# A change to a kernel

A Trainium2 kernel in Tile. Each change is traced through the code before it is run; then its result is given, and at the end why.

## The inputs

From the reference program:

~~~python
D_MODEL = 2048
BATCH = 1
SEQ = 256
DEPTH = 1
DEC_BATCH = 8
DEC_SEQ = 8
PAST_LEN = 2048
PAGE_SIZE = 128
N_META = 16
D_HALF = D_MODEL // 2
DK_A = 128
DV_A = 128
H_A = D_HALF // DV_A
H_B = 4
DV_B = D_HALF // H_B
DK_B = DV_B // 2
ALPHA_RANK = 16
GATE_TEMP = 16.0
D_MIX = H_A * DV_A + H_B * DV_B
D_FF = 5632
CHUNK = 64
EPS = 1e-6
PROJ_WIDTHS = (H_A * DK_A, H_A * DK_A, H_A * DV_A, H_A * DV_A,
               H_B * DK_B, H_B * DK_B, H_B * DV_B, H_B * DV_B, ALPHA_RANK)
D_IN_PROJ = sum(PROJ_WIDTHS)
SPLIT_IDX = [int(v) for v in np.cumsum(PROJ_WIDTHS)[:-1]]
kernel_name = "hymba_hgrn2_gla_macaron_step"
_drawn_inputs = setup_inputs
def setup_inputs(seed: int = 0) -> dict:
    key = jax.random.key(seed)
    ks = jax.random.split(key, 24)
    nrm = lambda k, shape, s: jax.random.normal(k, shape, jnp.float32) * s
    gain = lambda k, shape: 1.0 + nrm(k, shape, 0.02)
    return {
        "x_prompt": nrm(ks[0], (BATCH, SEQ, D_MODEL), 1.0),
        "x_sample": nrm(ks[1], (DEC_BATCH, DEC_SEQ, D_MODEL), 1.0),
        "state_hgrn": nrm(ks[2], (DEPTH, DEC_BATCH, H_A, DK_A, DV_A), 0.5),
        "state_gla": nrm(ks[3], (DEPTH, DEC_BATCH, H_B, DK_B, DV_B), 0.5),
        "meta_tokens": nrm(ks[4], (N_META, D_MODEL), 1.0),
        "lb_logits": nrm(ks[5], (DEPTH + 1, H_A * DK_A), 0.5),
        "ffn1_norm": gain(ks[6], (DEPTH, D_MODEL)),
        "w_ffn1_in": nrm(ks[7], (DEPTH, D_MODEL, 2 * D_FF), D_MODEL ** -0.5),
        "w_ffn1_out": nrm(ks[8], (DEPTH, D_FF, D_MODEL), D_FF ** -0.5),
        "mix_norm": gain(ks[9], (DEPTH, D_MODEL)),
        "w_in": nrm(ks[10], (DEPTH, D_MODEL, D_IN_PROJ), D_MODEL ** -0.5),
        "w_alpha_up": nrm(ks[11], (DEPTH, ALPHA_RANK, H_B * DK_B), ALPHA_RANK ** -0.5),
        "b_alpha": nrm(ks[12], (DEPTH, H_B * DK_B), 0.1),
        "gnorm_a": gain(ks[13], (DEPTH, H_A * DV_A)),
        "gnorm_b": gain(ks[14], (DEPTH, H_B * DV_B)),
        "w_out": nrm(ks[15], (DEPTH, D_MIX, D_MODEL), D_MIX ** -0.5),
        "ffn2_norm": gain(ks[16], (DEPTH, D_MODEL)),
        "w_ffn2_in": nrm(ks[17], (DEPTH, D_MODEL, 2 * D_FF), D_MODEL ** -0.5),
        "w_ffn2_out": nrm(ks[18], (DEPTH, D_FF, D_MODEL), D_FF ** -0.5),
        "final_norm": gain(ks[19], (D_MODEL,)),
    }
def setup_inputs(seed=0):
    import zlib
    import numpy as np
    out = dict(_drawn_inputs(seed))
    spreads = {}
    factors = {'ffn1_norm': 4.801,
     'gnorm_a': 7.553,
     'gnorm_b': 7.755,
     'ffn2_norm': 8.0,
     'final_norm': 2.907}
    for name, (base, spread) in spreads.items():
        noise = np.random.default_rng([zlib.crc32(name.encode()), seed]).standard_normal(out[name].shape)
        drawn = base * np.exp(spread * noise) if base else spread * noise
        out[name] = __import__('jax').numpy.asarray(drawn.astype(out[name].dtype))
    for name, factor in factors.items():
        out[name] = (out[name] * factor).astype(out[name].dtype)
    return out
~~~

## The kernel

This version passes the check below.

~~~python
from contextlib import ExitStack
import concourse.bass as bass
import concourse.tile as tile
from concourse import mybir
F32 = mybir.dt.float32
F32R = mybir.dt.float32r
AF = mybir.ActivationFunctionType
ALU = mybir.AluOpType
AX = mybir.AxisListType
PSUM = bass.MemoryType.PSUM
P = 128
D = 2048
KT = D // P
SEQ = 256
NB = 8
NS = 64
META = 16
NO = SEQ + NS
NT = NO + META
FF = 5632
FT = FF // P
FG = 4
FPG = FT // FG
HA = 8
HB = 4
EPS = 1e-6
QSCALE = 128 ** -0.5
GATE_TEMP = 16.0
LEVELS = (1, 2, 4, 8, 16)
UNIT = 1024
HEADS = [("a", 0), ("a", 1), ("b", 0), ("b", 1), ("b", 2), ("b", 3),
         ("a", 2), ("a", 3), ("a", 4), ("a", 5), ("a", 6), ("a", 7)]
def head_ktiles(kind, i):
    return [i] if kind == "a" else [HA + 2 * i, HA + 2 * i + 1]
WOUT_ORDER = [k for hd in HEADS for k in head_ktiles(*hd)]
PASSES = [WOUT_ORDER[4 * i:4 * i + 4] for i in range(4)]
C_ID = 0
C_MASK = 128
C_SEL = C_MASK + 192
C_NEGK = C_SEL + 32
C_NEGV = C_NEGK + 1
C_SEQ = C_NEGV + 1
C_ALL = C_SEQ + 4
V_N1, V_NM, V_N2, V_NF = 0, 16, 32, 48
V_GA = 64
V_GB = 72
V_LB = 80
V_BA = 96
V_ALL = 100
def hybrid_step(tc, xT, w1i, w1o, win, wal, wup, wou, w2i, w2o, vec, cst_in, s0a, s0b,
                y, spa, spb, ssa, ssb):
    nc = tc.nc
    ctx = ExitStack()
    with ctx:
        cst = ctx.enter_context(tc.tile_pool(name="cst", bufs=1))
        rawp = ctx.enter_context(tc.tile_pool(name="rawp", bufs=3))
        whp = ctx.enter_context(tc.tile_pool(name="whp", bufs=3))
        wlp = ctx.enter_context(tc.tile_pool(name="wlp", bufs=3))
        tmp = ctx.enter_context(tc.tile_pool(name="tmp", bufs=2))
        psm = ctx.enter_context(tc.tile_pool(name="psm", bufs=1, space=PSUM))
        h = cst.tile([P, KT, NT], F32, name="h")
        uh = cst.tile([P, KT, NT], F32R, name="uh")
        ul = cst.tile([P, KT, NT], F32R, name="ul")
        v = cst.tile([P, V_ALL], F32, name="v")
        con = cst.tile([P, C_ALL], F32, name="con")
        ones = cst.tile([P, 3, P], F32, name="ones")
        eps = cst.tile([P, 1], F32, name="eps")
        R = cst.tile([P, NT], F32, name="R")
        acc = cst.tile([P, NT], F32, name="acc")
        nc.sync.dma_start(v, vec)
        for k in range(KT):
            nc.sync.dma_start(h[:, k], xT[:, k])
        nc.gpsimd.memset(ones[:, 0], 1.0 / D)
        nc.gpsimd.memset(ones[:, 1], 1.0 / 128)
        nc.gpsimd.memset(ones[:, 2], 1.0 / 256)
        nc.gpsimd.memset(eps, EPS)
        def bank(tag, name, bufs):
            return psm.tile([P, 512], F32, tag=tag, name=name, bufs=bufs)
        def mmbank(name):
            return bank("mm", name, 3)
        def stage(src, cols, name):
            r = rawp.tile([P, UNIT], F32, tag="raw", name="r" + name)
            nc.sync.dma_start(r[:, :cols], src)
            a = whp.tile([P, UNIT], F32R, tag="wh", name="a" + name)
            nc.scalar.copy(a[:, :cols], r[:, :cols])
            b = wlp.tile([P, UNIT], F32R, tag="wl", name="b" + name)
            nc.vector.tensor_tensor(out=b[:, :cols], in0=r[:, :cols], in1=a[:, :cols].bitcast(F32),
                                    op=ALU.subtract)
            return a, b
        def mm3(ps, units, xs):
            n = len(xs)
            k = 0
            for a, b, j0, kt in units:
                for j in range(j0, j0 + kt):
                    s = slice(j * P, (j + 1) * P)
                    xh, xl = xs[k]
                    nc.tensor.matmul(ps, a[:, s], xh, start=(k == 0), stop=False)
                    nc.tensor.matmul(ps, a[:, s], xl, start=False, stop=False)
                    nc.tensor.matmul(ps, b[:, s], xh, start=False, stop=(k == n - 1))
                    k += 1
            assert k == n
        def proj(src, n, name):
            units = [(*stage(src[:, q * UNIT:(q + 1) * UNIT], UNIT, f"{name}_{q}"), 0, 8) for q in range(2)]
            ps = mmbank("p" + name)[:, :n]
            mm3(ps, units, [(uh[:, k, :n], ul[:, k, :n]) for k in range(KT)])
            return ps
        def split(dst_h, dst_l, src):
            nc.scalar.copy(dst_h, src)
            nc.vector.tensor_tensor(out=dst_l, in0=src, in1=dst_h.bitcast(F32), op=ALU.subtract)
        def sumsq(k, n):
            sq = tmp.tile([P, NT], F32, tag="t0", name="sq")
            nc.scalar.activation(sq[:, :n], h[:, k, :n], AF.Square)
            if k == 0:
                nc.vector.tensor_copy(acc[:, :n], sq[:, :n])
            else:
                nc.vector.tensor_tensor(out=acc[:, :n], in0=acc[:, :n], in1=sq[:, :n], op=ALU.add)
        def normsplit(k, n, voff):
            u = tmp.tile([P, NT], F32, tag="t1", name="u")
            nc.vector.tensor_scalar(u[:, :n], h[:, k, :n], v[:, voff + k:voff + k + 1], None, op0=ALU.mult)
            split(uh[:, k, :n], ul[:, k, :n], u[:, :n])
        def rsq(dst, src, n):
            t = tmp.tile([P, NT], F32, tag="t2", name="lnv")
            nc.scalar.activation(t[:, :n], src, AF.Ln, bias=eps)
            nc.scalar.activation(dst, t[:, :n], AF.Exp, scale=-0.5)
        def rstd(n):
            ps = mmbank("pr")[:, :n]
            nc.tensor.matmul(ps, ones[:, 0], acc[:, :n], start=True, stop=True)
            rsq(R[:, :n], ps, n)
        def ffn(tagn, wi, wo, n, after):
            with tc.tile_pool(name="hid" + tagn, bufs=2) as hidp:
                hid = {}
                def gin(g):
                    hh = hidp.tile([P, FPG, n], F32R, tag="hh", name="hh")
                    hl = hidp.tile([P, FPG, n], F32R, tag="hl", name="hl")
                    hid[g] = (hh, hl)
                    for j in range(FPG):
                        m = (g * FPG + j) * 2
                        pg = proj(wi[m], n, f"{tagn}g{m}")
                        pu = proj(wi[m + 1], n, f"{tagn}u{m}")
                        gs = tmp.tile([P, NT], F32, tag="t0", name="gs")[:, :n]
                        sg = tmp.tile([P, NT], F32, tag="t1", name="sg")[:, :n]
                        us = tmp.tile([P, NT], F32, tag="t2", name="us")[:, :n]
                        nc.vector.tensor_tensor(out=gs, in0=pg, in1=R[:, :n], op=ALU.mult)
                        nc.scalar.activation(sg, gs, AF.Sigmoid)
                        nc.vector.tensor_tensor(out=us, in0=pu, in1=R[:, :n], op=ALU.mult)
                        nc.vector.tensor_tensor(out=gs, in0=gs, in1=sg, op=ALU.mult)
                        nc.vector.tensor_tensor(out=us, in0=us, in1=gs, op=ALU.mult)
                        split(hh[:, j], hl[:, j], us)
                def gout(g):
                    hh, hl = hid[g]
                    for m in range(KT):
                        src = wo[g * KT + m]
                        units = [(*stage(src[:, :768], 768, f"{tagn}o{g}_{m}a"), 0, 6),
                                 (*stage(src[:, 768:], 640, f"{tagn}o{g}_{m}b"), 0, 5)]
                        ps = mmbank("po")[:, :n]
                        mm3(ps, units, [(hh[:, j], hl[:, j]) for j in range(FPG)])
                        nc.vector.scalar_tensor_tensor(out=h[:, m, :n], in0=ps, scalar=0.5, in1=h[:, m, :n],
                                                       op0=ALU.mult, op1=ALU.add)
                        if g == FG - 1:
                            after(m)
                for g in range(FG):
                    gin(g)
                    if g:
                        gout(g - 1)
                gout(FG - 1)
        def enter(voff, n):
            def f(k):
                normsplit(k, n, voff)
                sumsq(k, n)
            return f
        e1 = enter(V_N1, NT)
        for k in range(KT):
            e1(k)
        rstd(NT)
        nc.sync.dma_start(con, cst_in)
        ffn("f1", w1i, w1o, NT, enter(V_NM, NT))
        rstd(NT)
        with ExitStack() as mx:
            one = mx.enter_context(tc.tile_pool(name="mone", bufs=1))
            two = mx.enter_context(tc.tile_pool(name="mtwo", bufs=2))
            ident = con[:, C_ID:C_ID + P]
            lbt = one.tile([P, 5, HA], F32, name="lbt")
            l0 = v[:, V_LB:V_LB + HA]
            l1 = v[:, V_LB + HA:V_LB + 2 * HA]
            mxl, e0, e1_, lb, om = (lbt[:, i] for i in range(5))
            nc.vector.tensor_tensor(out=mxl, in0=l0, in1=l1, op=ALU.max)
            nc.vector.tensor_tensor(out=e0, in0=l0, in1=mxl, op=ALU.subtract)
            nc.vector.tensor_tensor(out=e1_, in0=l1, in1=mxl, op=ALU.subtract)
            nc.scalar.activation(e0, e0, AF.Exp)
            nc.scalar.activation(e1_, e1_, AF.Exp)
            nc.vector.tensor_tensor(out=e1_, in0=e0, in1=e1_, op=ALU.add)
            nc.vector.reciprocal(e1_, e1_)
            nc.vector.tensor_tensor(out=lb, in0=e0, in1=e1_, op=ALU.mult)
            nc.vector.tensor_scalar(om, lb, -1.0, 1.0, op0=ALU.mult, op1=ALU.add)
            at = [one.tile([P, 2, P], F32, name=f"at{i}") for i in range(2)]
            ats = [one.tile([NS, NS], F32, name=f"ats{i}") for i in range(2)]
            for t in at + ats:
                nc.gpsimd.memset(t, 0.0)
            wup_sb = one.tile([32, 512], F32, name="wup_sb")
            nc.sync.dma_start(wup_sb[0:16], wup)
            nc.sync.dma_start(wup_sb[16:32], wup)
            wal_r = rawp.tile([P, UNIT], F32, tag="raw", name="wal_r")[:, :256].rearrange("p (k c) -> p k c", k=KT)
            nc.sync.dma_start(wal_r, wal)
            wal_s = whp.tile([P, UNIT], F32R, tag="wh", name="wal_s")[:, :512].rearrange("p (k c) -> p k c", k=KT)
            nc.scalar.copy(wal_s[:, :, 0:16], wal_r)
            nc.vector.tensor_tensor(out=wal_s[:, :, 16:32], in0=wal_r, in1=wal_s[:, :, 0:16].bitcast(F32),
                                    op=ALU.subtract)
            pal = mmbank("pal")[0:32, :NT]
            for k in range(KT):
                nc.tensor.matmul(pal, wal_s[:, k], uh[:, k], start=(k == 0), stop=False)
                nc.tensor.matmul(pal, wal_s[:, k], ul[:, k], start=False, stop=(k == KT - 1))
            al = one.tile([32, NT], F32, name="al")
            nc.vector.tensor_tensor(out=al, in0=pal, in1=R[0:32], op=ALU.mult)
            def scbank(name):
                return bank("sc", name, 3)
            def chain(hd, q, k, g):
                def lev(name, n):
                    return one.tile([P, n], F32, tag=name, name=name,
                                    bufs=2 if name in ("Q128", "T8", "T128") else 1)
                q1 = lev("Q1", NO)
                nc.vector.tensor_tensor(out=q1, in0=q, in1=g[:, :NO], op=ALU.mult)
                Q = {0: q, 1: q1}
                K = {0: k, 1: k}
                T = {1: g}
                b = 1
                while b < 128:
                    nq = NO if b < 8 else SEQ
                    nk = NT if b < 16 else SEQ
                    qn = lev(f"Q{2 * b}", nq)
                    kn = lev(f"K{2 * b}", nk)
                    def halves(a, n, b=b):
                        w = a[:, :n].rearrange("p (c s t) -> p c s t", s=2, t=b)
                        return w[:, :, 0], w[:, :, 1]
                    ql, qr = halves(Q[b], nq)
                    dl, dr = halves(qn, nq)
                    Tb = T[b].rearrange("p (c s) -> p c s", s=2)
                    tl, tr = Tb[:, :, 0], Tb[:, :, 1]
                    cq, ck = nq // (2 * b), nk // (2 * b)
                    nc.vector.tensor_tensor(out=dr, in0=qr, op=ALU.mult,
                                            in1=tl[:, :cq].unsqueeze(2).broadcast_to([P, cq, b]))
                    nc.vector.tensor_copy(dl, ql)
                    kl, kr = halves(K[b], nk)
                    dl, dr = halves(kn, nk)
                    nc.vector.tensor_tensor(out=dl, in0=kl, op=ALU.mult,
                                            in1=tr[:, :ck].unsqueeze(2).broadcast_to([P, ck, b]))
                    nc.vector.tensor_copy(dr, kr)
                    nt = (NT if b < 4 else (NT if b == 4 else SEQ)) // (2 * b)
                    tn = lev(f"T{2 * b}", nt if nt % 2 == 0 else nt + 1)
                    nc.vector.tensor_tensor(out=tn[:, :nt], in0=tl[:, :nt], in1=tr[:, :nt], op=ALU.mult)
                    T[2 * b] = tn
                    Q[2 * b] = qn
                    K[2 * b] = kn
                    b *= 2
                return Q, K, T
            def scan(n, hd, Q, K, T, vs, gates, otiles):
                kind, hi = hd
                ndv = len(vs)
                dv = P * ndv
                A1 = scbank("A1")
                A2 = scbank("A2")
                lv = (0,) + LEVELS
                for i, b in enumerate(lv):
                    for c in range(2):
                        for g in range(4):
                            s = slice(128 * c + 32 * g, 128 * c + 32 * g + 32)
                            nc.tensor.matmul(A1[32 * g:32 * g + 32, 192 * c + 32 * i:192 * c + 32 * i + 32],
                                             K[b][:, s], Q[b][:, s], start=True, stop=True)
                for i, b in enumerate(lv[:4]):
                    for g in range(2):
                        s = slice(SEQ + 32 * g, SEQ + 32 * g + 32)
                        nc.tensor.matmul(A1[32 * g:32 * g + 32, 384 + 32 * i:384 + 32 * i + 32],
                                         K[b][:, s], Q[b][:, s], start=True, stop=True)
                for c in range(2):
                    for o in (0, 64):
                        ks = slice(128 * c + o, 128 * c + o + 32)
                        qs = slice(128 * c + o + 32, 128 * c + o + 64)
                        nc.tensor.matmul(A2[o:o + 32, 32 * c:32 * c + 32], K[32][:, ks], Q[32][:, qs],
                                         start=True, stop=True)
                for c in range(2):
                    nc.tensor.matmul(A2[0:64, 64 + 64 * c:128 + 64 * c], K[64][:, 128 * c:128 * c + 64],
                                     Q[64][:, 128 * c + 64:128 * c + 128], start=True, stop=True)
                A = at[n % 2]
                As = ats[n % 2]
                am = two.tile([P, 512], F32, tag="am", name="am", bufs=1)
                mk = con[:, C_MASK:C_MASK + 192]
                nc.vector.tensor_tensor(out=am[:, :384].rearrange("p (c m) -> p c m", c=2), op=ALU.mult,
                                        in0=A1[:, :384].rearrange("p (c m) -> p c m", c=2),
                                        in1=mk.unsqueeze(1).broadcast_to([P, 2, 192]))
                nc.vector.tensor_tensor(out=am[0:64, 384:], in0=A1[0:64, 384:], in1=mk[0:64, :128], op=ALU.mult)
                ac = two.tile([P, 2, 32], F32, tag="ac", name="ac", bufs=1)
                nc.vector.tensor_reduce(out=ac, in_=am[:, :384].rearrange("p (c l t) -> p c t l", c=2, l=6),
                                        axis=AX.X, op=ALU.add)
                for g in range(4):
                    r = slice(32 * g, 32 * g + 32)
                    nc.vector.tensor_copy(A[r, :, r], ac[r])
                for g in range(2):
                    r = slice(32 * g, 32 * g + 32)
                    nc.vector.tensor_reduce(out=As[r, r], in_=am[r, 384:].rearrange("p (l t) -> p t l", l=4),
                                            axis=AX.X, op=ALU.add)
                nc.scalar.copy(A[0:32, :, 32:64], A2[0:32, 0:64].rearrange("p (c t) -> p c t", c=2))
                nc.scalar.copy(A[64:96, :, 96:128], A2[64:96, 0:64].rearrange("p (c t) -> p c t", c=2))
                nc.scalar.copy(A[0:64, :, 64:128], A2[0:64, 64:192].rearrange("p (c t) -> p c t", c=2))
                yield
                ktok = two.tile([P, 3, P], F32, tag="ktok", name="ktok", bufs=1)
                vtok = two.tile([P, 3, 256], F32, tag="vtok", name="vtok", bufs=1)
                def totok(dst, srcs):
                    tp = scbank("tp")
                    for i, sr in enumerate(srcs):
                        w = sr.shape[-1]
                        nc.tensor.transpose(tp[:w, i * P:i * P + P], sr, ident)
                    nc.scalar.copy(dst[:, 0:2], tp[:, 0:256].rearrange("p (c k) -> p c k", c=2))
                    nc.scalar.copy(dst[0:80, 2], tp[0:80, 256:384])
                totok(ktok, [K[128][:, 0:128], K[128][:, 128:256], K[16][:, SEQ:NT]])
                for d in range(ndv):
                    totok(vtok[:, :, d * P:d * P + P], [vs[d][:, 0:128], vs[d][:, 128:256], vs[d][:, SEQ:NT]])
                def stacked(src, neg, tag):
                    rp = two.tile([P, 2, 4, 32], F32, tag="rp", name="rp", bufs=1)
                    nc.scalar.copy(rp, src[:, SEQ:NO].rearrange("p (w t) -> p w t", w=2).unsqueeze(2)
                                   .broadcast_to([P, 2, 4, 32]))
                    tp = scbank("tq")
                    for w in range(2):
                        nc.tensor.transpose(tp[:, w * P:w * P + P], rp[:, w].rearrange("p r t -> p (r t)"), ident)
                    hi_ = two.tile([P, 256], F32R, tag="hi_", name="hi_", bufs=1)
                    nc.scalar.copy(hi_, tp[:, :256])
                    o = two.tile([P, 256], F32R, tag=tag, name=tag, bufs=1)
                    nc.vector.scalar_tensor_tensor(out=o, in0=hi_.bitcast(F32), scalar=con[:, neg:neg + 1],
                                                   in1=tp[:, :256], op0=ALU.mult, op1=ALU.add)
                    return o
                kst = stacked(K[8], C_NEGK, "kst")
                vex = {}
                for d in range(ndv):
                    vst = stacked(vs[d], C_NEGV, "vst")
                    for w in range(2):
                        vx = two.tile([P, 4, P], F32R, tag="vx", name="vx", bufs=4)
                        for j in range(4):
                            nc.vector.tensor_scalar(vx[:, j], vst[:, w * P:w * P + P].bitcast(F32),
                                                    con[:, C_SEQ + j:C_SEQ + j + 1], None, op0=ALU.mult)
                        vex[w, d] = vx
                s0 = []
                if kind == "a":
                    st = two.tile([P, NB, P], F32, tag="s0", name="s0", bufs=3)
                    nc.sync.dma_start(st, s0a[hi])
                    s0 = [st[:, 0:4], st[:, 4:8]]
                else:
                    for w in range(2):
                        st = two.tile([P, 4, 256], F32, tag="s0", name="s0", bufs=3)
                        nc.sync.dma_start(st, s0b[hi, w])
                        s0.append(st)
                X = scbank("X")
                for w in range(2):
                    for g in range(4):
                        nc.tensor.matmul(X[32 * g:32 * g + 32, w * dv:w * dv + dv],
                                         Q[8][:, SEQ + 32 * w:SEQ + 32 * w + 32], s0[w][:, g], start=True, stop=True)
                xs = two.tile([P, 512], F32, tag="am", name="xs", bufs=1)
                nc.scalar.copy(xs[:, :2 * dv], X[:, :2 * dv])
                S = []
                for c, kk, vv in ((0, ktok[64:80, 2], vtok[64:80, 2, :dv]),
                                  (1, ktok[:, 0], vtok[:, 0, :dv]), (2, ktok[:, 1], vtok[:, 1, :dv])):
                    kv = scbank("kv")[:, :dv]
                    nc.tensor.matmul(kv, kk, vv, start=True, stop=True)
                    sn = two.tile([P, 256], F32, tag=f"S{c}", name=f"S{c}", bufs=1)[:, :dv]
                    if c == 0:
                        nc.scalar.copy(sn, kv)
                    else:
                        nc.vector.scalar_tensor_tensor(out=sn, in0=S[-1], scalar=T[128][:, c - 1:c], in1=kv,
                                                       op0=ALU.mult, op1=ALU.add)
                    S.append(sn)
                nc.sync.dma_start((spa if kind == "a" else spb)[:, hi], S[2])
                yield
                op = []
                for d in range(ndv):
                    o = bank("o", "o", 2)[:, :NO]
                    dd = slice(d * P, d * P + P)
                    for c in range(2):
                        r = slice(128 * c, 128 * c + 128)
                        nc.tensor.matmul(o[:, r], vtok[:, c, dd], A[:, c], start=True, stop=False)
                        nc.tensor.matmul(o[:, r], S[c][:, dd], Q[128][:, r], start=False, stop=True)
                    nc.tensor.matmul(o[:, SEQ:NO], vtok[0:64, 2, dd], As, start=True, stop=False)
                    for w in range(2):
                        nc.tensor.matmul(o[:, SEQ + 32 * w:SEQ + 32 * w + 32], xs[:, w * dv + d * P:w * dv + d * P + P],
                                         con[:, C_SEL:C_SEL + 32], start=False, stop=(w == 1))
                    op.append(o)
                sqs = []
                for d in range(ndv):
                    sq = tmp.tile([P, NO], F32, tag="osq", name="osq")
                    nc.scalar.activation(sq, op[d], AF.Square)
                    sqs.append(sq)
                for w in range(2):
                    for d in range(ndv):
                        pp = scbank("pp")
                        nc.tensor.matmul(pp, kst[:, w * P:w * P + P], vex[w, d].rearrange("p j v -> p (j v)"),
                                         start=True, stop=True)
                        for j in range(4):
                            sl = s0[w][:, j, d * P:d * P + P]
                            nc.vector.scalar_tensor_tensor(out=sl, in0=sl,
                                                           scalar=T[8][:, 32 + 4 * w + j:33 + 4 * w + j],
                                                           in1=pp[:, j * P:j * P + P], op0=ALU.mult, op1=ALU.add)
                if kind == "a":
                    nc.sync.dma_start(ssa[hi], st)
                else:
                    for w in range(2):
                        nc.sync.dma_start(ssb[hi, w], s0[w])
                yield
                pms = scbank("pms")[:, :NO]
                for d in range(ndv):
                    nc.tensor.matmul(pms, ones[:, ndv], sqs[d], start=(d == 0), stop=(d == ndv - 1))
                rs = tmp.tile([P, NT], F32, tag="t1", name="rs")[:, :NO]
                rsq(rs, pms, NO)
                for d in range(ndv):
                    on = tmp.tile([P, NT], F32, tag="t0", name="on")[:, :NO]
                    nc.vector.tensor_tensor(out=on, in0=op[d], in1=rs, op=ALU.mult)
                    kt = head_ktiles(kind, hi)[d]
                    nc.vector.scalar_tensor_tensor(out=on, in0=on, scalar=v[:, V_GA + kt:V_GA + kt + 1], in1=gates[d],
                                                   op0=ALU.mult, op1=ALU.mult)
                    oh, ol = otiles[d]
                    split(oh, ol, on)
                yield
            queue = []
            def advance():
                for _ in range(2 if len(queue) > 1 else 1):
                    if queue:
                        try:
                            next(queue[0])
                        except StopIteration:
                            queue.pop(0)
            mt = [0]
            def mtile(n, name):
                ps = proj(win[mt[0]], n, name)
                mt[0] += 1
                return ps
            otile = {}
            def gate(name):
                ps = mtile(NO, name)
                gs = tmp.tile([P, NT], F32, tag="t0", name="gsx")[:, :NO]
                sg = tmp.tile([P, NT], F32, tag="t1", name="sgx")[:, :NO]
                nc.vector.tensor_tensor(out=gs, in0=ps, in1=R[:, :NO], op=ALU.mult)
                nc.scalar.activation(sg, gs, AF.Sigmoid)
                return gs, sg
            def vtile(name, i):
                ps = mtile(NT, name)
                t = two.tile([P, NT], F32, tag=f"v{i}", name="vt", bufs=1)
                nc.vector.tensor_tensor(out=t, in0=ps, in1=R, op=ALU.mult)
                return t
            def gatetile(name, i):
                gs, sg = gate(name)
                t = two.tile([P, NO], F32, tag=f"g{i}", name="gt", bufs=2)
                nc.vector.tensor_tensor(out=t, in0=gs, in1=sg, op=ALU.mult)
                return t
            def head(n, hd):
                kind, hi = hd
                nm = f"{kind}{hi}"
                if kind == "a":
                    ps = mtile(NT, nm + "f")
                    advance()
                    q = one.tile([P, NO], F32, tag="Q0", name="q")
                    k = one.tile([P, NT], F32, tag="K0", name="k")
                    g = one.tile([P, NT], F32, tag="T1", name="g")
                    fs = tmp.tile([P, NT], F32, tag="t0", name="fs")
                    nc.vector.tensor_tensor(out=fs, in0=ps, in1=R, op=ALU.mult)
                    nc.scalar.activation(fs, fs, AF.Sigmoid)
                    nc.vector.tensor_scalar(g, fs, om[:, hi:hi + 1], lb[:, hi:hi + 1], op0=ALU.mult, op1=ALU.add)
                    nc.vector.tensor_scalar(k, g, -1.0, 1.0, op0=ALU.mult, op1=ALU.add)
                    gs, sg = gate(nm + "q")
                    advance()
                    nc.vector.scalar_tensor_tensor(out=q, in0=gs, scalar=QSCALE, in1=sg, op0=ALU.mult, op1=ALU.mult)
                else:
                    advance()
                    q = one.tile([P, NO], F32, tag="Q0", name="q")
                    k = one.tile([P, NT], F32, tag="K0", name="k")
                    g = one.tile([P, NT], F32, tag="T1", name="g")
                    pz = scbank("pz")[:, :NT]
                    nc.tensor.matmul(pz, wup_sb[:, hi * P:hi * P + P], al, start=True, stop=True)
                    yv = tmp.tile([P, NT], F32, tag="t0", name="yv")
                    nc.scalar.activation(yv, pz, AF.Identity, bias=v[:, V_BA + hi:V_BA + hi + 1])
                    ab = tmp.tile([P, NT], F32, tag="t1", name="ab")
                    nc.scalar.activation(ab, yv, AF.Abs)
                    nc.scalar.activation(ab, ab, AF.Exp, scale=-1.0)
                    nc.scalar.activation(ab, ab, AF.Ln, bias=1.0)
                    nc.vector.scalar_tensor_tensor(out=ab, in0=yv, scalar=0.0, in1=ab, op0=ALU.min, op1=ALU.subtract)
                    nc.scalar.activation(g, ab, AF.Exp, scale=1.0 / GATE_TEMP)
                    ps = mtile(NO, nm + "q")
                    nc.vector.scalar_tensor_tensor(out=q, in0=ps, scalar=QSCALE, in1=R[:, :NO], op0=ALU.mult,
                                                   op1=ALU.mult)
                    ps = mtile(NT, nm + "k")
                    advance()
                    nc.vector.tensor_tensor(out=k, in0=ps, in1=R, op=ALU.mult)
                QKT = chain(hd, q, k, g)
                vs = []
                for d in range(len(head_ktiles(*hd))):
                    vs.append(vtile(f"{nm}v{d}", d))
                    advance()
                gts = []
                for d in range(len(vs)):
                    gts.append(gatetile(f"{nm}g{d}", d))
                    advance()
                ots = []
                for kt in head_ktiles(*hd):
                    oh = two.tile([P, NO], F32R, tag="oh", name="oh", bufs=8)
                    ol = two.tile([P, NO], F32R, tag="ol", name="ol", bufs=8)
                    otile[kt] = (oh, ol)
                    ots.append((oh, ol))
                queue.append(scan(n, hd, *QKT, vs, gts, ots))
            def outpass(i, after=None):
                xs = [otile[kt] for kt in PASSES[i]]
                for m in range(0, KT, 2):
                    a, b = stage(wou[i, m // 2], UNIT, f"w{i}_{m}")
                    for j in range(2):
                        ps = mmbank("pw")[:, :NO]
                        mm3(ps, [(a, b, 4 * j, 4)], xs)
                        nc.vector.tensor_tensor(out=h[:, m + j, :NO], in0=h[:, m + j, :NO], in1=ps, op=ALU.add)
                        if after:
                            after(m + j)
                    if m % 4 == 2:
                        advance()
            for n, hd in enumerate(HEADS):
                head(n, hd)
                if n == 4:
                    outpass(0)
                if n == 6:
                    outpass(1)
            outpass(2)
            while queue:
                advance()
            outpass(3, enter(V_N2, NO))
        rstd(NO)
        ffn("f2", w2i, w2o, NO, lambda m: sumsq(m, NO))
        rstd(NO)
        for k in range(KT):
            yt = tmp.tile([P, NT], F32, tag="t0", name="yt")[:, :NO]
            nc.vector.scalar_tensor_tensor(out=yt, in0=h[:, k, :NO], scalar=v[:, V_NF + k:V_NF + k + 1],
                                           in1=R[:, :NO], op0=ALU.mult, op1=ALU.mult)
            nc.sync.dma_start(y[:, k], yt)
def _constants(np):
    c = np.zeros((P, C_ALL), np.float32)
    c[:, C_ID:C_ID + P] = np.eye(P, dtype=np.float32)
    s = np.arange(32)[:, None]
    t = np.arange(32)[None, :]
    ms = [(s == t)]
    for b in LEVELS:
        ms.append((s // (2 * b) == t // (2 * b)) & ((s // b) % 2 == 0) & ((t // b) % 2 == 1))
    c[:, C_MASK:C_MASK + 192] = np.tile(np.concatenate(ms, 1), (4, 1))
    r = np.arange(P)
    c[:, C_SEL:C_SEL + 32] = ((r[:, None] % 32 == t) & (t // 8 == r[:, None] // 32))
    c[:, C_NEGK] = -((r // 32) % 2)
    c[:, C_NEGV] = -(r // 64)
    for j in range(4):
        c[:, C_SEQ + j] = (r % 32) // 8 == j
    return c
def _win_tiles():
    o = {}
    at = 0
    for nm, n in (("qa", 8), ("fa", 8), ("ia", 8), ("ga", 8), ("qb", 4), ("kb", 4), ("vb", 8), ("rb", 8)):
        o[nm] = at
        at += n
    tl = []
    for kind, i in HEADS:
        if kind == "a":
            tl += [o["fa"] + i, o["qa"] + i, o["ia"] + i, o["ga"] + i]
        else:
            tl += [o["qb"] + i, o["kb"] + i, o["vb"] + 2 * i, o["vb"] + 2 * i + 1, o["rb"] + 2 * i, o["rb"] + 2 * i + 1]
    return tl
def kernel(**inputs):
    import numpy as np
    import concourse.bacc as bacc
    from concourse.bass_utils import run_bass_kernel_spmd
    g = {k: np.asarray(a) for k, a in inputs.items()}
    con = np.ascontiguousarray
    def col(a):
        return a.reshape(-1, P).T
    x = np.concatenate([g["x_prompt"].reshape(SEQ, D), g["x_sample"].reshape(NS, D), g["meta_tokens"]], 0)
    def ffn_in(w):
        return con(w.reshape(KT, P, 2, FT, P).transpose(3, 2, 1, 0, 4)).reshape(2 * FT, P, D)
    def ffn_out(w):
        return con(w.reshape(FG, FPG, P, KT, P).transpose(0, 3, 2, 1, 4)).reshape(FG * KT, P, FPG * P)
    w_in = g["w_in"].reshape(D, -1)
    main = w_in[:, :56 * P].reshape(KT, P, 56, P).transpose(2, 1, 0, 3)
    wou = g["w_out"].reshape(KT, P, KT // 2, 2, P)
    s0a = g["state_hgrn"].reshape(NB, HA, P, P).transpose(1, 2, 0, 3)
    s0b = g["state_gla"].reshape(2, 4, HB, P, 256).transpose(2, 0, 3, 1, 4)
    arrays = {
        "xT": con(x.T.reshape(KT, P, NT).transpose(1, 0, 2)),
        "w1i": ffn_in(g["w_ffn1_in"][0]),
        "w1o": ffn_out(g["w_ffn1_out"][0]),
        "win": con(main[_win_tiles()]).reshape(56, P, D),
        "wal": con(w_in[:, 56 * P:].reshape(KT, P, 16).transpose(1, 0, 2)),
        "wup": con(g["w_alpha_up"][0]),
        "wou": con(np.stack([wou[p] for p in PASSES]).transpose(0, 3, 2, 4, 1, 5)).reshape(4, 8, P, UNIT),
        "w2i": ffn_in(g["w_ffn2_in"][0]),
        "w2o": ffn_out(g["w_ffn2_out"][0]),
        "vec": con(np.concatenate([col(g["ffn1_norm"]), col(g["mix_norm"]), col(g["ffn2_norm"]), col(g["final_norm"]),
                                   col(g["gnorm_a"]), col(g["gnorm_b"]), col(g["lb_logits"]), col(g["b_alpha"])], 1)),
        "cst": _constants(np),
        "s0a": con(s0a).reshape(HA, P, NB, P),
        "s0b": con(s0b),
    }
    outs = {"y": (P, KT, NO), "spa": (P, HA, P), "spb": (P, HB, 256), "ssa": (HA, P, NB, P), "ssb": (HB, 2, P, 4, 256)}
    nc = bacc.Bacc("TRN2", target_bir_lowering=False, num_devices=1)
    args = [nc.dram_tensor("i_" + n, a.shape, mybir.dt.from_np(a.dtype), kind="ExternalInput").ap()
            for n, a in arrays.items()]
    args += [nc.dram_tensor("o_" + n, s, F32, kind="ExternalOutput").ap() for n, s in outs.items()]
    with tile.TileContext(nc) as tc:
        hybrid_step(tc, *args)
    res = run_bass_kernel_spmd(nc, [{"i_" + n: a for n, a in arrays.items()}], core_ids=[0]).results[0]
    yT = res["o_y"].transpose(2, 1, 0).reshape(NO, D)
    return (con(yT[:SEQ]).reshape(1, SEQ, D), con(yT[SEQ:]).reshape(NB, 8, D),
            con(res["o_spa"].transpose(1, 0, 2)).reshape(1, 1, HA, P, P),
            con(res["o_spb"].transpose(1, 0, 2)).reshape(1, 1, HB, P, 256),
            con(res["o_ssa"].transpose(2, 0, 1, 3)).reshape(1, NB, HA, P, P),
            con(res["o_ssb"].transpose(1, 3, 0, 2, 4)).reshape(1, NB, HB, P, 256))
~~~

## The check

Each version is built for the chip and then run in the instruction-level simulator with its race detector on. The run must end, and the outputs must be finite and agree with the reference within bounds. A version can fail by a data race, a semaphore race, a deadlock, NaN or inf, wrong values, a read of memory that it has not written, or a refusal by the build. The simulator fills memory that was never written with NaN and refuses most reads of bytes that still belong to an earlier tile. Tile gives a tile its slot at its first write; tiles of one tag take their slots in the order in which the code first writes them, while other ready work may be reordered; a deadlock over slots is found when the kernel is built. The race detector takes semaphore waits and drains, with what follows from them, as order. Queue order serves between TensorE's matmuls and transposes, except in the row-tile case below; on another engine it does not order a compute instruction's write after an earlier compute instruction's read, whatever the distance. It also counts as data races, when nothing orders them, two engines on one PSUM bank and 32-partition quadrant, reads included; two matmuls from different row tiles of one tiling mode into one bank and quadrant; and two Pool instructions in which different Q7 cores both read or both write the same 16 partitions, the cores being counted from each operand's start partition. A wait on an engine's compute instruction covers its earlier compute instructions. Most reads of SBUF or PSUM bytes last written under another tensor's name are refused, padding included.

## Change 1, to the kernel above

~~~diff
--- before.py
+++ after.py
@@ -33,7 +33,12 @@
 def head_ktiles(kind, i):
     return [i] if kind == "a" else [HA + 2 * i, HA + 2 * i + 1]
 WOUT_ORDER = [k for hd in HEADS for k in head_ktiles(*hd)]
-PASSES = [WOUT_ORDER[4 * i:4 * i + 4] for i in range(4)]
+PASSES = [WOUT_ORDER[a:b] for a, b in ((0, 4), (4, 8), (8, 11), (11, 16))]
+def pass_units(i):
+    n = len(PASSES[i])
+    per = UNIT // (n * P)
+    return [list(range(m, m + per)) for m in range(0, KT, per)]
+PASS_AT = [sum(len(p) for p in PASSES[:i]) * D * P for i in range(len(PASSES))]
 C_ID = 0
 C_MASK = 128
 C_SEL = C_MASK + 192
@@ -67,9 +72,6 @@
         eps = cst.tile([P, 1], F32, name="eps")
         R = cst.tile([P, NT], F32, name="R")
         acc = cst.tile([P, NT], F32, name="acc")
-        nc.sync.dma_start(v, vec)
-        for k in range(KT):
-            nc.sync.dma_start(h[:, k], xT[:, k])
         nc.gpsimd.memset(ones[:, 0], 1.0 / D)
         nc.gpsimd.memset(ones[:, 1], 1.0 / 128)
         nc.gpsimd.memset(ones[:, 2], 1.0 / 256)
@@ -78,6 +80,8 @@
             return psm.tile([P, 512], F32, tag=tag, name=name, bufs=bufs)
         def mmbank(name):
             return bank("mm", name, 3)
+        def scbank(name):
+            return bank("sc", name, 3)
         def stage(src, cols, name):
             r = rawp.tile([P, UNIT], F32, tag="raw", name="r" + name)
             nc.sync.dma_start(r[:, :cols], src)
@@ -87,46 +91,53 @@
             nc.vector.tensor_tensor(out=b[:, :cols], in0=r[:, :cols], in1=a[:, :cols].bitcast(F32),
                                     op=ALU.subtract)
             return a, b
-        def mm3(ps, units, xs):
+        def mm3(ps, units, xs, first=True, last=True):
             n = len(xs)
             k = 0
             for a, b, j0, kt in units:
                 for j in range(j0, j0 + kt):
                     s = slice(j * P, (j + 1) * P)
                     xh, xl = xs[k]
-                    nc.tensor.matmul(ps, a[:, s], xh, start=(k == 0), stop=False)
+                    nc.tensor.matmul(ps, a[:, s], xh, start=(first and k == 0), stop=False)
                     nc.tensor.matmul(ps, a[:, s], xl, start=False, stop=False)
-                    nc.tensor.matmul(ps, b[:, s], xh, start=False, stop=(k == n - 1))
+                    nc.tensor.matmul(ps, b[:, s], xh, start=False, stop=(last and k == n - 1))
                     k += 1
             assert k == n
+        def us(k0, k1, n):
+            return [(uh[:, k, :n], ul[:, k, :n]) for k in range(k0, k1)]
         def proj(src, n, name):
             units = [(*stage(src[:, q * UNIT:(q + 1) * UNIT], UNIT, f"{name}_{q}"), 0, 8) for q in range(2)]
             ps = mmbank("p" + name)[:, :n]
-            mm3(ps, units, [(uh[:, k, :n], ul[:, k, :n]) for k in range(KT)])
+            mm3(ps, units, us(0, KT, n))
             return ps
         def split(dst_h, dst_l, src):
             nc.scalar.copy(dst_h, src)
             nc.vector.tensor_tensor(out=dst_l, in0=src, in1=dst_h.bitcast(F32), op=ALU.subtract)
+        def square(k, n):
+            sq = tmp.tile([P, NT], F32, tag="t0", name="sq")[:, :n]
+            nc.scalar.activation(sq, h[:, k, :n], AF.Square)
+            return sq
         def sumsq(k, n):
-            sq = tmp.tile([P, NT], F32, tag="t0", name="sq")
-            nc.scalar.activation(sq[:, :n], h[:, k, :n], AF.Square)
+            sq = square(k, n)
             if k == 0:
-                nc.vector.tensor_copy(acc[:, :n], sq[:, :n])
+                nc.vector.tensor_copy(acc[:, :n], sq)
             else:
-                nc.vector.tensor_tensor(out=acc[:, :n], in0=acc[:, :n], in1=sq[:, :n], op=ALU.add)
+                nc.vector.tensor_tensor(out=acc[:, :n], in0=acc[:, :n], in1=sq, op=ALU.add)
         def normsplit(k, n, voff):
-            u = tmp.tile([P, NT], F32, tag="t1", name="u")
-            nc.vector.tensor_scalar(u[:, :n], h[:, k, :n], v[:, voff + k:voff + k + 1], None, op0=ALU.mult)
-            split(uh[:, k, :n], ul[:, k, :n], u[:, :n])
+            w = v[:, voff + k:voff + k + 1]
+            nc.scalar.activation(uh[:, k, :n], h[:, k, :n], AF.Identity, scale=w)
+            nc.vector.scalar_tensor_tensor(out=ul[:, k, :n], in0=h[:, k, :n], scalar=w,
+                                           in1=uh[:, k, :n].bitcast(F32), op0=ALU.mult, op1=ALU.subtract)
         def rsq(dst, src, n):
             t = tmp.tile([P, NT], F32, tag="t2", name="lnv")
+            tc.keep_in_program_order(nc.scalar.preload_act_table_set("natural_log_exp_and_others"))
             nc.scalar.activation(t[:, :n], src, AF.Ln, bias=eps)
             nc.scalar.activation(dst, t[:, :n], AF.Exp, scale=-0.5)
         def rstd(n):
-            ps = mmbank("pr")[:, :n]
+            ps = scbank("pr")[:, :n]
             nc.tensor.matmul(ps, ones[:, 0], acc[:, :n], start=True, stop=True)
             rsq(R[:, :n], ps, n)
-        def ffn(tagn, wi, wo, n, after):
+        def ffn(tagn, wi, wo, n, after, begin):
             with tc.tile_pool(name="hid" + tagn, bufs=2) as hidp:
                 hid = {}
                 def gin(g):
@@ -135,8 +146,13 @@
                     hid[g] = (hh, hl)
                     for j in range(FPG):
                         m = (g * FPG + j) * 2
-                        pg = proj(wi[m], n, f"{tagn}g{m}")
-                        pu = proj(wi[m + 1], n, f"{tagn}u{m}")
+                        if m in begun:
+                            pg, pu = begun[m]
+                        else:
+                            pg = proj(wi[m], n, f"{tagn}g{m}")
+                            if m == 0:
+                                rstd(n)
+                            pu = proj(wi[m + 1], n, f"{tagn}u{m}")
                         gs = tmp.tile([P, NT], F32, tag="t0", name="gs")[:, :n]
                         sg = tmp.tile([P, NT], F32, tag="t1", name="sg")[:, :n]
                         us = tmp.tile([P, NT], F32, tag="t2", name="us")[:, :n]
@@ -158,6 +174,7 @@
                                                        op0=ALU.mult, op1=ALU.add)
                         if g == FG - 1:
                             after(m)
+                begun = begin() if begin else {}
                 for g in range(FG):
                     gin(g)
                     if g:
@@ -168,13 +185,51 @@
                 normsplit(k, n, voff)
                 sumsq(k, n)
             return f
-        e1 = enter(V_N1, NT)
-        for k in range(KT):
-            e1(k)
-        rstd(NT)
-        nc.sync.dma_start(con, cst_in)
-        ffn("f1", w1i, w1o, NT, enter(V_NM, NT))
-        rstd(NT)
+        def begin():
+            nc.sync.dma_start(v, vec)
+            us0 = []
+            r = rawp.tile([P, UNIT], F32, tag="raw", name="rw0")
+            a = whp.tile([P, UNIT], F32R, tag="wh", name="aw0")
+            b = wlp.tile([P, UNIT], F32R, tag="wl", name="bw0")
+            H = KT // 2
+            ps = [(mmbank if i < 3 else scbank)(f"st{i}")[:, :NT] for i in range(4)]
+            for i in range(4):
+                ks = slice(2 * i, 2 * i + 2)
+                if i == 0:
+                    nc.sync.dma_start(h[:, 0], xT[:, 0])
+                c = slice(256 * i, 256 * i + 256)
+                nc.sync.dma_start(r[:, c], w1i[0][:, c])
+                if i == 0:
+                    nc.sync.dma_start(h[:, 1], xT[:, 1])
+                else:
+                    nc.sync.dma_start(h[:, ks], xT[:, ks])
+                for k in (2 * i, 2 * i + 1):
+                    normsplit(k, NT, V_N1)
+                    if k % 2 == 0:
+                        nc.scalar.copy(a[:, c], r[:, c])
+                        nc.vector.tensor_tensor(out=b[:, c], in0=r[:, c], in1=a[:, c].bitcast(F32), op=ALU.subtract)
+            mm3(ps[0], [(a, b, 0, H)], us(0, H, NT), last=False)
+            for i in range(1, 4):
+                un = stage(w1i[i][:, :UNIT], UNIT, f"w0{i}")
+                mm3(ps[i], [(*un, 0, H)], us(0, H, NT), last=False)
+                if i < 3:
+                    ks = slice(H + 4 * i - 4, H + 4 * i)
+                    nc.sync.dma_start(h[:, ks], xT[:, ks])
+                    for k in range(ks.start, ks.stop):
+                        normsplit(k, NT, V_N1)
+            for k in range(H):
+                sumsq(k, NT)
+            for i in range(4):
+                un = stage(w1i[i][:, UNIT:], UNIT, f"w1{i}")
+                mm3(ps[i], [(*un, 0, H)], us(H, KT, NT), first=False)
+                if i == 0:
+                    for k in range(H, KT):
+                        sumsq(k, NT)
+                if i == 1:
+                    rstd(NT)
+            nc.sync.dma_start(con, cst_in)
+            return {0: (ps[0], ps[1]), 2: (ps[2], ps[3])}
+        ffn("f1", w1i, w1o, NT, enter(V_NM, NT), begin)
         with ExitStack() as mx:
             one = mx.enter_context(tc.tile_pool(name="mone", bufs=1))
             two = mx.enter_context(tc.tile_pool(name="mtwo", bufs=2))
@@ -209,10 +264,9 @@
             for k in range(KT):
                 nc.tensor.matmul(pal, wal_s[:, k], uh[:, k], start=(k == 0), stop=False)
                 nc.tensor.matmul(pal, wal_s[:, k], ul[:, k], start=False, stop=(k == KT - 1))
+            rstd(NT)
             al = one.tile([32, NT], F32, name="al")
             nc.vector.tensor_tensor(out=al, in0=pal, in1=R[0:32], op=ALU.mult)
-            def scbank(name):
-                return bank("sc", name, 3)
             def chain(hd, q, k, g):
                 def lev(name, n):
                     return one.tile([P, n], F32, tag=name, name=name,
@@ -502,34 +556,53 @@
                 queue.append(scan(n, hd, *QKT, vs, gts, ots))
             def outpass(i, after=None):
                 xs = [otile[kt] for kt in PASSES[i]]
-                for m in range(0, KT, 2):
-                    a, b = stage(wou[i, m // 2], UNIT, f"w{i}_{m}")
-                    for j in range(2):
+                n = len(xs)
+                at = PASS_AT[i]
+                for ms in pass_units(i):
+                    cols = len(ms) * n * P
+                    a, b = stage(wou[at:at + P * cols].rearrange("(p c) -> p c", p=P), cols, f"w{i}_{ms[0]}")
+                    at += P * cols
+                    for j, m in enumerate(ms):
                         ps = mmbank("pw")[:, :NO]
-                        mm3(ps, [(a, b, 4 * j, 4)], xs)
-                        nc.vector.tensor_tensor(out=h[:, m + j, :NO], in0=h[:, m + j, :NO], in1=ps, op=ALU.add)
+                        mm3(ps, [(a, b, n * j, n)], xs)
+                        nc.vector.tensor_tensor(out=h[:, m, :NO], in0=h[:, m, :NO], in1=ps, op=ALU.add)
                         if after:
-                            after(m + j)
-                    if m % 4 == 2:
+                            after(m)
+                    if ms[-1] % 4 == 3:
                         advance()
             for n, hd in enumerate(HEADS):
                 head(n, hd)
                 if n == 4:
                     outpass(0)
-                if n == 6:
+                if n == 7:
                     outpass(1)
             outpass(2)
             while queue:
                 advance()
             outpass(3, enter(V_N2, NO))
-        rstd(NO)
-        ffn("f2", w2i, w2o, NO, lambda m: sumsq(m, NO))
-        rstd(NO)
-        for k in range(KT):
-            yt = tmp.tile([P, NT], F32, tag="t0", name="yt")[:, :NO]
-            nc.vector.scalar_tensor_tensor(out=yt, in0=h[:, k, :NO], scalar=v[:, V_NF + k:V_NF + k + 1],
-                                           in1=R[:, :NO], op0=ALU.mult, op1=ALU.mult)
-            nc.sync.dma_start(y[:, k], yt)
+        def leave(m):
+            if m < KT - 1:
+                sumsq(m, NO)
+            else:
+                last.append(square(m, NO))
+            nc.scalar.activation(h[:, m, :NO], h[:, m, :NO], AF.Identity, scale=v[:, V_NF + m:V_NF + m + 1])
+        last = []
+        ffn("f2", w2i, w2o, NO, leave, None)
+        tc.keep_in_program_order(nc.scalar.preload_act_table_set("natural_log_exp_and_others"))
+        ps = mmbank("pr")[:, :NO]
+        nc.tensor.matmul(ps, ones[:, 0], acc[:, :NO], start=True, stop=False)
+        nc.tensor.matmul(ps, ones[:, 0], last[0], start=False, stop=True)
+        pr = mmbank("prr")[:, :NO]
+        lnv = tmp.tile([P, NT], F32, tag="t2", name="lnv")[:, :NO]
+        nc.scalar.activation(lnv, ps, AF.Ln, bias=eps)
+        nc.scalar.activation(pr, lnv, AF.Exp, scale=-0.5)
+        nc.scalar.activation(R[:, :NO], lnv, AF.Exp, scale=-0.5)
+        for eng, r, k0, k1, step in ((nc.vector, pr, 0, 11, 2), (nc.gpsimd, R[:, :NO], 11, KT, 2)):
+            for k in range(k0, k1, step):
+                e = min(k + step, k1)
+                eng.tensor_tensor(out=h[:, k:e, :NO], in0=h[:, k:e, :NO], op=ALU.mult,
+                                  in1=r.unsqueeze(1).broadcast_to([P, e - k, NO]))
+                nc.sync.dma_start(y[:, k:e], h[:, k:e, :NO])
 def _constants(np):
     c = np.zeros((P, C_ALL), np.float32)
     c[:, C_ID:C_ID + P] = np.eye(P, dtype=np.float32)
@@ -574,7 +647,9 @@
         return con(w.reshape(FG, FPG, P, KT, P).transpose(0, 3, 2, 1, 4)).reshape(FG * KT, P, FPG * P)
     w_in = g["w_in"].reshape(D, -1)
     main = w_in[:, :56 * P].reshape(KT, P, 56, P).transpose(2, 1, 0, 3)
-    wou = g["w_out"].reshape(KT, P, KT // 2, 2, P)
+    wou = g["w_out"].reshape(KT, P, KT, P)
+    wou = np.concatenate([wou[PASSES[i]][:, :, ms].transpose(1, 2, 0, 3).ravel()
+                          for i in range(len(PASSES)) for ms in pass_units(i)])
     s0a = g["state_hgrn"].reshape(NB, HA, P, P).transpose(1, 2, 0, 3)
     s0b = g["state_gla"].reshape(2, 4, HB, P, 256).transpose(2, 0, 3, 1, 4)
     arrays = {
@@ -584,7 +659,7 @@
         "win": con(main[_win_tiles()]).reshape(56, P, D),
         "wal": con(w_in[:, 56 * P:].reshape(KT, P, 16).transpose(1, 0, 2)),
         "wup": con(g["w_alpha_up"][0]),
-        "wou": con(np.stack([wou[p] for p in PASSES]).transpose(0, 3, 2, 4, 1, 5)).reshape(4, 8, P, UNIT),
+        "wou": con(wou),
         "w2i": ffn_in(g["w_ffn2_in"][0]),
         "w2o": ffn_out(g["w_ffn2_out"][0]),
         "vec": con(np.concatenate([col(g["ffn1_norm"]), col(g["mix_norm"]), col(g["ffn2_norm"]), col(g["final_norm"]),
~~~

### Trace

1. Hunks in order.
 - `PASSES` becomes lengths 4, 4, 3, 5; `pass_units` and `PASS_AT` are new.
 - The `v` and `h` loads leave the top; `scbank` moves to function scope (tag "sc", 3 banks).
 - `mm3` gains `first`/`last`; `us` and `square` are new; `normsplit` drops the `t1` tile.
 - `rsq` preloads a table set; `rstd` takes an "sc" bank; `ffn` gains `begin` and calls `rstd` at `m == 0`.
 - `begin()` replaces the start of ffn1; the mixer's `rstd` follows `pal`.
 - `outpass` reads a flat `wou`; pass 1 moves to `n == 7`; the host packing changes.
 - The tail uses `leave`, `last`, a PSUM copy `pr` of the scale, and Vector plus Pool for the output.

2. Does the flat `wou` agree with its reader? The host selects `[n,P,KT,P]`, then `ms`, and `transpose(1, 2, 0, 3)` gives `[P, per, n, P]`. The device reads `(p c)` with `cols = len(ms)*n*P`, and tile `m` starts at column block `n*j`: m-major, then k. For n = 4, `per` = 2 and cols = 1024. For n = 3, `per` = 1024//384 = 2 and cols = 768. For n = 5, `per` = 1 and cols = 640. KT = 16 divides evenly each time. A pass holds n·16·128·128 = n·D·P elements, so `PASS_AT` gives 0, 4DP, 8DP, 11DP. The last end is 16DP, the whole array. The local `at` does not touch the list that `scan` reads.

3. Are output tiles written before a pass reads them? `WOUT_ORDER` = 0,1,8..15,2..7. Passes take heads {0,1,2}, {3,4}, {5,6}, {7..11}. A scan needs four `next` calls and one to end. Queue by hand:
 - Head 1 runs scan 0's four stages, leaving [0 done, 1].
 - Head 2 (six advances) finishes scan 1. Heads 3 and 4 finish scans 2 and 3, leaving [4].
 - Pass 0 advances at `ms[-1]` = 3, 7, 11, 15 and runs scan 4.
 - Head 5 pops it. Head 6 runs scan 5. Head 7 pops that and runs scan 6, leaving [6 done, 7].
 - Pass 1 now reads tiles 10–13, written by scans 3 and 4, and its advances run scan 7.
 - Head 8 pops. Head 9 runs scan 8, head 10 scan 9, head 11 scan 10.
 - Pass 2 reads 14, 15, 2 (scans 5, 6), long written. Its advances run scan 11, the loop drains the queue, and pass 3 follows.

4. Can "oh"/"ol" with 8 slots lock up? Tiles 0,1,8–13 fill them. Tiles 14, 15, 2, 3 reuse the slots that pass 0 frees. Tiles 4–7 need those of pass 1, which is emitted before scan 8 is even queued. Live at the end: 3 + 5 = 8. Exactly enough.

5. Does the moved pass break single-buffered chain tags? `chain` of a head overwrites Q1..Q64 and most K tiles; the old readers are stages 1 and 2. In head 7 the first advance pops scan 5 and runs stage 1 of scan 6, the second runs stage 2, then `QKT = chain(...)`. In head 8 scan 7 is already finished. Stages 3 and 4 read `Q128`, `T8`, `T128`, which have two buffers. No write in code order waits for a reader that comes later.

6. `begin()`: who writes what is read? `v` is loaded first. i = 0 loads h tiles 0 and 1; i = 1..3 load 2–7; then `ks` = slice(8,12) and slice(12,16). All 16 arrive, each followed by `normsplit`. The chunks `c` = 0..255, 256..511, 512..767, 768..1023 fill `r`, and even k = 2i copies each into `a` and `b`. `mm3(ps[0], [(a, b, 0, H)], ...)` covers eight slices of 128. Second halves use `w1i[i][:, UNIT:]` with `us(H, KT, NT)`.

7. Accumulation: the four groups stay open across other matmuls. `ps` takes three "mm" banks and one "sc" bank, all different. The first matmul has `start` only with `first=True`, the second half none. The Trainium skill's PSUM page says one `first_mm` clears the bits of its own bank alone, so open groups in different banks keep their sums. `rstd` between i = 1 and i = 2 takes a second "sc" bank, leaving `ps[3]` alone.

8. Slots in `begin()`: raw, wh and wl have three each. The fourth stage (`w03`) waits for rw0/aw0/bw0, released by the split and `mm3(ps[0])`, both earlier and needing only loaded data. "mm" banks st0–st2 are read in `gin` at m = 0 and 2 before m = 4 asks for another. The returned keys 0 and 2 match `w1i` 0..3. The name `us` in `gin` is local, and `gin` never calls the function.

9. The sums: k = 0..7 are added, k = 0 by copy, then 8..15 after the first second-half matmul, then `rstd(NT)` reads the full `acc`. R exists before any `gs`. In ffn2, `begun` is empty and `rstd(n)` runs at m = 0 between the projections, before R is used. In the mixer `rstd(NT)` precedes `al`, the first R reader there; `acc` came from `enter(V_NM, NT)`.

10. Is the new `normsplit` legal and right? ScalarE writes `uh` in F32R as Identity with a `[P,1]` scale, a form the skill's ScalarE page allows. Vector then computes `h*w - uh` with F32 inputs into F32R, the same residual as before. Matmul operands still come from instructions writing F32R.

11. `preload_act_table_set` and `keep_in_program_order`: their definitions are not printed. The named set holds both exp and ln per the ScalarE page, and Ln then Exp follow. If program order on ScalarE is imposed there, steps 4, 5 and 8 found no code-order inversion that could block.

12. The tail. `leave(m)` squares `h[:, m]` before scaling it in place; both are tracked accesses of h, and only the last group calls it, after h[m] is complete. For m = 15 the square stays in a "t0" slot; no later "t0" tile is written. Two matmuls, `start=True` then `stop=True`, sum acc (0..14) and `last[0]`: all 16.

13. `pr` is an F32 ScalarE write into its own PSUM bank, and Vector reads it as its only PSUM input. Pool takes `R` in SBUF, never PSUM. Ranges: Vector 0–10 (last trip k = 10, e = 11), Pool 11–12, 13–14, 15. They are disjoint slices of h; each is stored after its multiply by a dependency Tile sees. All Pool operands start at partition 0, so cores keep their own partitions.

14. Values: y = h·w·exp(−0.5·ln(ms+eps)), the old formula in another order. No pool grew: `t1` use shrank and PSUM stays 3 + 3 + 2 = 8 banks.

15. Weighing: no fault found. The riskiest new access is `ps[3]` in the "sc" tag held open while `rstd` takes another; `bank("sc", name, 3)` closes it. The residue is the two unprinted builder calls. The forecast is a pass.

Verdict before the run: it passes the check (chance of passing: 88 in 100).

### Result

The version passed the check.

## Why change 1 passed

A near version deadlocked:

~~~text
DeadlockException: Deadlock detected!
Tile pr_370 (needed by I-371, InstMatmult from kernel.py::138) is waiting for a slot of tag 'mm' of pool 'psm' (bufs=3); all of that tag's slots are held by st0_93, st1_94, st2_95.
Tile af1u4_1_528 (needed by I-529, InstTensorCopy from kernel.py::89) is waiting for a slot of tag 'wh' of pool 'whp' (bufs=3); all of that tag's slots are held by af1g4_0_461, af1g4_1_467, af1u4_0_522.
Tile rf1u6_0_652 (needed by I-653, InstDMACopy from kernel.py::87) is waiting for a slot of tag 'raw' of pool 'rawp' (bufs=3); all of that tag's slots are held by rf1g6_0_591, rf1g6_1_597, rf1u4_1_526.
[cut]
~~~

From that version to this one:

~~~diff
--- before.py
+++ after.py
@@ -135,5 +135,5 @@
             nc.scalar.activation(dst, t[:, :n], AF.Exp, scale=-0.5)
         def rstd(n):
-            ps = mmbank("pr")[:, :n]
+            ps = scbank("pr")[:, :n]
             nc.tensor.matmul(ps, ones[:, 0], acc[:, :n], start=True, stop=True)
             rsq(R[:, :n], ps, n)
~~~

The place most likely to break is the `rstd(NT)` that `begin()` calls at `i == 1`, while all four accumulation banks are still unread; the groups in `st2` and `st3` are still open, those in `st0` and `st1` have had their last matmul. `st0`, `st1` and `st2` fill the three "mm" banks and `st3` takes one "sc" bank. Those "mm" banks are freed only after `gin` multiplies them by `R`, as in `in0=pg, in1=R[:, :n]`, and `R` is what `rstd` produces.

Hence `rstd` must not ask for an "mm" bank. `ps = scbank("pr")[:, :n]` takes the second of three "sc" banks, so the matmul over `acc` can run, `R` is written, and `gin` releases the groups.

The near version has `mmbank("pr")` on that line. Its message shows the wait that, with the code above, closes the cycle: `pr_370`, needed by I-371, waits for "mm" while `st0_93`, `st1_94` and `st2_95` hold every slot. The waits on "wh" and "raw" are likely the weight stages queued behind it.

The deciding rule is in the code and the message: a tile needs a free slot of its tag, and no slot is freed while its last reader depends on the waiting tile. The build found the cycle, so that version gave no program.

The trace in hindsight. The forecast was right. Step 7 decided it, with `rstd` on a second "sc" bank; step 15 named the same place. Neither said that the "mm" banks wait on `R`, which is why the bank choice is a matter of deadlock.

Step 5 is false in "Stages 3 and 4 read `Q128`, `T8`, `T128`": stage 3 reads `Q128` and `T8`, `T128` is read in stage 2 by the state update, and stage 4 reads none of them. Its conclusion stands.

Step 11 rested on the unprinted `preload_act_table_set` and `keep_in_program_order`. The pass settles that doubt for the build and the simulator; behaviour on the chip was not run.

To carry over. When a change keeps PSUM accumulation groups unevacuated across a reduction whose result their evacuation needs, count the slots of the tag from which that reduction takes its bank, and check that one is free without evacuating those groups.
